# Expert gather stage: reordered waits ahead of the indirect row load on the Pool queue, with a small Pool instruction between them

A Trainium2 kernel in raw Bass, reviewed for correctness before it was run.

## The reference

~~~python
import math
import jax, jax.numpy as jnp
from jax import lax
import numpy as np
D_MODEL = 1024
BATCH = 1
SEQ = 1024
DEPTH = 1
DEC_BATCH = 8
DEC_SEQ = 1
PAST_LEN = 8192
PAGE_SIZE = 128
GDN_HEAD_DIM = 128
GDN_WIDTH = D_MODEL // 2
GDN_HEADS = GDN_WIDTH // GDN_HEAD_DIM
GDN_CHUNK = 64
CONV_WIDTH = 4
S5_CH_PER_GROUP = 16
S5_WIDTH = D_MODEL - GDN_WIDTH
S5_GROUPS = S5_WIDTH // S5_CH_PER_GROUP
S5_STATE = 64
MIX_WIDTH = GDN_WIDTH + S5_WIDTH
QKV_WIDTH = 3 * GDN_WIDTH
IN_COLS = QKV_WIDTH + GDN_WIDTH + 2 * GDN_HEADS + S5_WIDTH
N_EXPERTS = 16
N_EXPERT_GROUPS = 4
EXPERTS_PER_GROUP = N_EXPERTS // N_EXPERT_GROUPS
TOP_K = 2
D_EXPERT = 256
NORM_EPS = 1e-6
kernel_name = 'hymba_gdn_s5_grouped_moe_step'
def rms_norm(x, g):
    xf = x.astype(jnp.float32)
    y = xf * lax.rsqrt(jnp.mean(xf * xf, axis=-1, keepdims=True) + NORM_EPS)
    return (y * g.astype(jnp.float32)).astype(x.dtype)
def l2_normalize(x):
    return x * lax.rsqrt(jnp.sum(x * x, axis=-1, keepdims=True) + NORM_EPS)
def causal_short_conv(x, buf, w):
    L = x.shape[1]
    xp = jnp.concatenate([buf.astype(x.dtype), x], axis=1)
    y = xp[:, 0:L] * w[0]
    for i in range(1, CONV_WIDTH):
        y = y + xp[:, i:i + L] * w[i]
    return jax.nn.silu(y), xp[:, -(CONV_WIDTH - 1):]
def gdn_chunked(q, k, v, g, beta, s0):
    Bn, L, H, DK = q.shape
    C = min(GDN_CHUNK, L)
    pad = (-L) % C
    if pad:
        pw = ((0, 0), (0, pad), (0, 0), (0, 0))
        q, k, v = jnp.pad(q, pw), jnp.pad(k, pw), jnp.pad(v, pw)
        g, beta = jnp.pad(g, pw[:3]), jnp.pad(beta, pw[:3])
    N = (L + pad) // C
    def blocks(t):
        return jnp.moveaxis(t.reshape((Bn, N, C) + t.shape[2:]), 3, 2)
    q, k, v, g, beta = blocks(q), blocks(k), blocks(v), blocks(g), blocks(beta)
    G = jnp.cumsum(g, axis=-1)
    pos = jnp.arange(C)
    incl = pos[:, None] >= pos[None, :]
    strict = pos[:, None] > pos[None, :]
    decay = jnp.exp(jnp.where(incl, G[..., :, None] - G[..., None, :], -jnp.inf))
    kk = jnp.einsum('bnhid,bnhjd->bnhij', k, k)
    lmat = jnp.where(strict, beta[..., :, None] * kk * decay, 0.0)
    eG = jnp.exp(G)
    rhs = jnp.concatenate([(beta * eG)[..., None] * k, beta[..., None] * v], axis=-1)
    sol = lax.linalg.triangular_solve(lmat + jnp.eye(C, dtype=lmat.dtype), rhs,
                                      left_side=True, lower=True, unit_diagonal=True)
    w_blk, u0_blk = sol[..., :DK], sol[..., DK:]
    attn = jnp.einsum('bnhid,bnhjd->bnhij', q, k) * decay
    qg = q * eG[..., None]
    kd = k * jnp.exp(G[..., -1:] - G)[..., None]
    g_last = eG[..., -1]
    def step(s, xs):
        w_c, u0_c, qg_c, attn_c, kd_c, gl_c = xs
        u = u0_c - jnp.einsum('bhcd,bhde->bhce', w_c, s)
        o = jnp.einsum('bhcd,bhde->bhce', qg_c, s) + jnp.einsum('bhij,bhje->bhie', attn_c, u)
        s = gl_c[..., None, None] * s + jnp.einsum('bhcd,bhce->bhde', kd_c, u)
        return s, o
    xs = (w_blk, u0_blk, qg, attn, kd, g_last)
    xs = tuple(jnp.moveaxis(t, 1, 0) for t in xs)
    s_final, o = lax.scan(step, s0, xs)
    o = jnp.moveaxis(jnp.moveaxis(o, 0, 1), 2, 3).reshape(Bn, N * C, H, -1)[:, :L]
    return o, s_final
def s5_scan(u, x0, lam_re, lam_im, log_dt, b_re, b_im, c_re, c_im, d):
    f32 = jnp.float32
    Bn, L, _ = u.shape
    uf = u.astype(f32).reshape(Bn, L, S5_GROUPS, S5_CH_PER_GROUP)
    lam = lax.complex(lam_re.astype(f32), lam_im.astype(f32))
    dt = jnp.exp(log_dt.astype(f32))[:, None]
    lam_bar = jnp.exp(lam * dt)
    b = lax.complex(b_re.astype(f32), b_im.astype(f32))
    b_bar = ((lam_bar - 1) / lam)[..., None] * b
    bu = jnp.einsum('blgc,gpc->blgp', uf.astype(jnp.complex64), b_bar)
    bu = bu.at[:, 0].add(lam_bar * x0)
    a = jnp.broadcast_to(lam_bar, bu.shape)
    def combine(e1, e2):
        a1, b1 = e1
        a2, b2 = e2
        return a2 * a1, a2 * b1 + b2
    _, xs = lax.associative_scan(combine, (a, bu), axis=1)
    c = lax.complex(c_re.astype(f32), c_im.astype(f32))
    y = jnp.real(jnp.einsum('blgp,gcp->blgc', xs, c))
    y = y + d.astype(f32).reshape(S5_GROUPS, S5_CH_PER_GROUP) * uf
    return y.reshape(Bn, L, S5_WIDTH), xs[:, -1]
def hybrid_mixer(h, conv_buf, s_gdn, x0_s5, w_in, conv_w, a_log, dt_bias, gdn_norm_g,
                 lam_re, lam_im, log_dt, b_re, b_im, c_re, c_im, s5_d, glu_w, glu_b,
                 s5_norm_g, w_out):
    f32 = jnp.float32
    Bn, L, _ = h.shape
    proj = h @ w_in
    cuts = [QKV_WIDTH, QKV_WIDTH + GDN_WIDTH, QKV_WIDTH + GDN_WIDTH + GDN_HEADS,
            QKV_WIDTH + GDN_WIDTH + 2 * GDN_HEADS]
    qkv, z, beta_raw, alpha_raw, u = jnp.split(proj, cuts, axis=-1)
    qkv, new_buf = causal_short_conv(qkv, conv_buf, conv_w)
    q, k, v = jnp.split(qkv.astype(f32), 3, axis=-1)
    hs = (Bn, L, GDN_HEADS, GDN_HEAD_DIM)
    q = l2_normalize(q.reshape(hs)) * (GDN_HEAD_DIM ** -0.5)
    k = l2_normalize(k.reshape(hs))
    v = v.reshape(hs)
    beta = jax.nn.sigmoid(beta_raw.astype(f32))
    g = -jnp.exp(a_log.astype(f32)) * jax.nn.softplus(alpha_raw.astype(f32) + dt_bias.astype(f32))
    o, s_new = gdn_chunked(q, k, v, g, beta, s_gdn.astype(f32))
    o = rms_norm(o, gdn_norm_g) * jax.nn.silu(z.astype(f32).reshape(hs))
    o_a = o.reshape(Bn, L, GDN_WIDTH).astype(h.dtype)
    y, x_new = s5_scan(u, x0_s5, lam_re, lam_im, log_dt, b_re, b_im, c_re, c_im, s5_d)
    y = jax.nn.gelu(y).astype(h.dtype)
    y = y * jax.nn.sigmoid(y @ glu_w + glu_b)
    o_b = rms_norm(y, s5_norm_g)
    out = jnp.concatenate([o_a, o_b], axis=-1) @ w_out
    return out, new_buf, s_new, x_new
def grouped_moe(h, w_router, b_router, w_gate, w_up, w_down):
    Bn, L, D = h.shape
    t = h.reshape(-1, D)
    T = t.shape[0]
    scores = jax.nn.sigmoid((t @ w_router).astype(jnp.float32))
    sel = scores + b_router.astype(jnp.float32)
    grp_top = lax.top_k(sel.reshape(T, N_EXPERT_GROUPS, EXPERTS_PER_GROUP), TOP_K)[0]
    best_group = jnp.argmax(jnp.sum(grp_top, axis=-1), axis=-1)
    in_group = (jnp.arange(N_EXPERTS) // EXPERTS_PER_GROUP)[None, :] == best_group[:, None]
    _, idx = lax.top_k(jnp.where(in_group, sel, -jnp.inf), TOP_K)
    wts = jnp.take_along_axis(scores, idx, axis=-1)
    wts = wts / jnp.sum(wts, axis=-1, keepdims=True)
    combine = jnp.sum(jax.nn.one_hot(idx, N_EXPERTS, dtype=jnp.float32) * wts[..., None], axis=1)
    hg = jnp.einsum('td,edf->tef', t, w_gate)
    hu = jnp.einsum('td,edf->tef', t, w_up)
    act = jax.nn.silu(hg) * hu * combine[..., None].astype(t.dtype)
    out = jnp.einsum('tef,efd->td', act, w_down)
    return out.reshape(Bn, L, D)
def trunk(x, c, st_conv, st_gdn, st_re, st_im, norm1_g, norm2_g, w_ada, b_ada, w_in, conv_w,
          a_log, dt_bias, gdn_norm_g, s5_lambda_re, s5_lambda_im, s5_log_dt, s5_b_re, s5_b_im,
          s5_c_re, s5_c_im, s5_d, s5_glu_w, s5_glu_b, s5_norm_g, w_out, w_router, b_router,
          w_gate, w_up, w_down, final_g):
    f32 = jnp.float32
    bufs, gdns, res, ims = [], [], [], []
    for l in range(DEPTH):
        mod = (jax.nn.silu(c) @ w_ada[l] + b_ada[l])[:, None, :]
        sh1, sc1, gt1, sh2, sc2, gt2 = jnp.split(mod, 6, axis=-1)
        hn = rms_norm(x, norm1_g[l]) * (1 + sc1) + sh1
        x0 = lax.complex(st_re[l].astype(f32), st_im[l].astype(f32))
        mix, nb, ns, nx = hybrid_mixer(
            hn, st_conv[l], st_gdn[l], x0, w_in[l], conv_w[l], a_log[l], dt_bias[l],
            gdn_norm_g[l], s5_lambda_re[l], s5_lambda_im[l], s5_log_dt[l], s5_b_re[l],
            s5_b_im[l], s5_c_re[l], s5_c_im[l], s5_d[l], s5_glu_w[l], s5_glu_b[l],
            s5_norm_g[l], w_out[l])
        x = x + gt1 * mix
        hn = rms_norm(x, norm2_g[l]) * (1 + sc2) + sh2
        x = x + gt2 * grouped_moe(hn, w_router, b_router, w_gate[l], w_up[l], w_down[l])
        bufs.append(nb)
        gdns.append(ns)
        res.append(jnp.real(nx))
        ims.append(jnp.imag(nx))
    y = rms_norm(x, final_g)
    return y, jnp.stack(bufs), jnp.stack(gdns), jnp.stack(res), jnp.stack(ims)
def setup_inputs(seed: int = 0) -> dict:
    key = jax.random.key(seed)
    ks = iter(jax.random.split(key, 48))
    f32 = jnp.float32
    def nrm(shape, scale):
        return scale * jax.random.normal(next(ks), shape, f32)
    def unif(shape, lo, hi):
        return jax.random.uniform(next(ks), shape, f32, lo, hi)
    x_prompt = nrm((BATCH, SEQ, D_MODEL), 1.0)
    x_sample = nrm((DEC_BATCH, DEC_SEQ, D_MODEL), 1.0)
    c_prompt = nrm((BATCH, D_MODEL), 1.0)
    c_sample = nrm((DEC_BATCH, D_MODEL), 1.0)
    state_conv = nrm((DEPTH, DEC_BATCH, CONV_WIDTH - 1, QKV_WIDTH), 1.0)
    state_gdn = nrm((DEPTH, DEC_BATCH, GDN_HEADS, GDN_HEAD_DIM, GDN_HEAD_DIM), 0.3)
    state_s5_re = nrm((DEPTH, DEC_BATCH, S5_GROUPS, S5_STATE), 0.1)
    state_s5_im = nrm((DEPTH, DEC_BATCH, S5_GROUPS, S5_STATE), 0.1)
    norm1_g = 1.0 + nrm((DEPTH, D_MODEL), 0.02)
    norm2_g = 1.0 + nrm((DEPTH, D_MODEL), 0.02)
    w_ada = nrm((DEPTH, D_MODEL, 6 * D_MODEL), 0.2 * D_MODEL ** -0.5)
    b_ada = nrm((DEPTH, 6 * D_MODEL), 0.02)
    w_in = nrm((DEPTH, D_MODEL, IN_COLS), D_MODEL ** -0.5)
    conv_w = nrm((DEPTH, CONV_WIDTH, QKV_WIDTH), CONV_WIDTH ** -0.5)
    a_log = jnp.log(unif((DEPTH, GDN_HEADS), 1.0, 16.0))
    dt = jnp.exp(unif((DEPTH, GDN_HEADS), math.log(1e-3), math.log(1e-1)))
    dt_bias = dt + jnp.log(-jnp.expm1(-dt))
    gdn_norm_g = 1.0 + nrm((DEPTH, GDN_HEAD_DIM), 0.02)
    n = jnp.arange(S5_STATE, dtype=f32)
    s5_lambda_re = -0.5 + nrm((DEPTH, S5_GROUPS, S5_STATE), 0.01)
    s5_lambda_im = math.pi * n + nrm((DEPTH, S5_GROUPS, S5_STATE), 0.01)
    s5_log_dt = unif((DEPTH, S5_GROUPS), math.log(1e-3), math.log(1e-1))
    b_scale = (2 * S5_CH_PER_GROUP) ** -0.5
    s5_b_re = nrm((DEPTH, S5_GROUPS, S5_STATE, S5_CH_PER_GROUP), b_scale)
    s5_b_im = nrm((DEPTH, S5_GROUPS, S5_STATE, S5_CH_PER_GROUP), b_scale)
    c_scale = (2 * S5_STATE) ** -0.5
    s5_c_re = nrm((DEPTH, S5_GROUPS, S5_CH_PER_GROUP, S5_STATE), c_scale)
    s5_c_im = nrm((DEPTH, S5_GROUPS, S5_CH_PER_GROUP, S5_STATE), c_scale)
    s5_d = nrm((DEPTH, S5_WIDTH), 1.0)
    s5_glu_w = nrm((DEPTH, S5_WIDTH, S5_WIDTH), S5_WIDTH ** -0.5)
    s5_glu_b = nrm((DEPTH, S5_WIDTH), 0.02)
    s5_norm_g = 1.0 + nrm((DEPTH, S5_WIDTH), 0.02)
    w_out = nrm((DEPTH, MIX_WIDTH, D_MODEL), MIX_WIDTH ** -0.5)
    w_router = nrm((D_MODEL, N_EXPERTS), D_MODEL ** -0.5)
    b_router = nrm((N_EXPERTS,), 0.01)
    w_gate = nrm((DEPTH, N_EXPERTS, D_MODEL, D_EXPERT), D_MODEL ** -0.5)
    w_up = nrm((DEPTH, N_EXPERTS, D_MODEL, D_EXPERT), D_MODEL ** -0.5)
    w_down = nrm((DEPTH, N_EXPERTS, D_EXPERT, D_MODEL), D_EXPERT ** -0.5)
    final_g = 1.0 + nrm((D_MODEL,), 0.02)
    return {
        'x_prompt': x_prompt, 'x_sample': x_sample, 'c_prompt': c_prompt, 'c_sample': c_sample,
        'state_conv': state_conv, 'state_gdn': state_gdn,
        'state_s5_re': state_s5_re, 'state_s5_im': state_s5_im,
        'norm1_g': norm1_g, 'norm2_g': norm2_g, 'w_ada': w_ada, 'b_ada': b_ada,
        'w_in': w_in, 'conv_w': conv_w, 'a_log': a_log, 'dt_bias': dt_bias,
        'gdn_norm_g': gdn_norm_g, 's5_lambda_re': s5_lambda_re, 's5_lambda_im': s5_lambda_im,
        's5_log_dt': s5_log_dt, 's5_b_re': s5_b_re, 's5_b_im': s5_b_im,
        's5_c_re': s5_c_re, 's5_c_im': s5_c_im, 's5_d': s5_d,
        's5_glu_w': s5_glu_w, 's5_glu_b': s5_glu_b, 's5_norm_g': s5_norm_g,
        'w_out': w_out, 'w_router': w_router, 'b_router': b_router,
        'w_gate': w_gate, 'w_up': w_up, 'w_down': w_down, 'final_g': final_g,
    }
def reference(x_prompt, x_sample, c_prompt, c_sample, state_conv, state_gdn, state_s5_re,
              state_s5_im, norm1_g, norm2_g, w_ada, b_ada, w_in, conv_w, a_log, dt_bias,
              gdn_norm_g, s5_lambda_re, s5_lambda_im, s5_log_dt, s5_b_re, s5_b_im, s5_c_re,
              s5_c_im, s5_d, s5_glu_w, s5_glu_b, s5_norm_g, w_out, w_router, b_router,
              w_gate, w_up, w_down, final_g):
    weights = (norm1_g, norm2_g, w_ada, b_ada, w_in, conv_w, a_log, dt_bias, gdn_norm_g,
               s5_lambda_re, s5_lambda_im, s5_log_dt, s5_b_re, s5_b_im, s5_c_re, s5_c_im,
               s5_d, s5_glu_w, s5_glu_b, s5_norm_g, w_out, w_router, b_router,
               w_gate, w_up, w_down, final_g)
    bp = x_prompt.shape[0]
    zero_conv = jnp.zeros((DEPTH, bp, CONV_WIDTH - 1, QKV_WIDTH), x_prompt.dtype)
    zero_gdn = jnp.zeros((DEPTH, bp, GDN_HEADS, GDN_HEAD_DIM, GDN_HEAD_DIM), jnp.float32)
    zero_s5 = jnp.zeros((DEPTH, bp, S5_GROUPS, S5_STATE), jnp.float32)
    y_prompt, conv_p, gdn_p, s5re_p, s5im_p = trunk(
        x_prompt, c_prompt, zero_conv, zero_gdn, zero_s5, zero_s5, *weights)
    y_sample, conv_s, gdn_s, s5re_s, s5im_s = trunk(
        x_sample, c_sample, state_conv, state_gdn, state_s5_re, state_s5_im, *weights)
    return (y_prompt, y_sample, conv_p, gdn_p, s5re_p, s5im_p, conv_s, gdn_s, s5re_s, s5im_s)
_drawn_inputs = setup_inputs
def setup_inputs(seed=0):
    import zlib
    import numpy as np
    out = dict(_drawn_inputs(seed))
    spreads = {}
    factors = {'norm2_g': 6.088,
     'gdn_norm_g': 8.0,
     's5_lambda_re': 3.785,
     's5_c_re': 8.0,
     's5_c_im': 8.0,
     's5_glu_b': 8.0,
     's5_norm_g': 8.0,
     'b_router': 4.26,
     'final_g': 2.849}
    for name, (base, spread) in spreads.items():
        noise = np.random.default_rng([zlib.crc32(name.encode()), seed]).standard_normal(out[name].shape)
        drawn = base * np.exp(spread * noise) if base else spread * noise
        out[name] = __import__('jax').numpy.asarray(drawn.astype(out[name].dtype))
    for name, factor in factors.items():
        out[name] = (out[name] * factor).astype(out[name].dtype)
    return out
~~~

## The kernel before

This version passed the check below.

Parts that the change does not touch are left out, as marked.

~~~python
from contextlib import ExitStack
import concourse.bass as bass
from concourse import mybir
ALU = mybir.AluOpType
ACT = mybir.ActivationFunctionType
AX = mybir.AxisListType
F32 = mybir.dt.float32
I32 = mybir.dt.int32
U32 = mybir.dt.uint32
P = 128
D = 1024
KD = D // P
SEQ = 1024
NT = SEQ // P
DEC = 8
T = SEQ + DEC
HEADS = 4
GW = 512
QKV = 3 * GW
MQ = QKV // P
CW = 4
GROUPS = 32
CH = 16
ST = 64
LAGS = 8
NCH = SEQ // LAGS
EXPERTS = 16
FE = 256
EPS = 1e-6
SEG = T // 3
PI2 = 6.283185307179586
class Steps:
    def __init__(self, sem, at):
        self.sem, self.at, self.n = sem, at, 0
    def did(self, ins, name=None):
        ins.then_inc(self.sem, 1)
        self.n += 1
        if name is not None:
            self.at[name] = self.n
    def wait(self, eng, name):
        eng.wait_ge(self.sem, self.at.get(name, 1))
    def drain(self, eng):
        if self.n:
            eng.wait_ge(self.sem, self.n)
def emit(nc, A, O, marks):
    ctx = ExitStack()
    def sem(name):
        return ctx.enter_context(nc.semaphore(name))
    def steps(name):
        return Steps(sem(name), marks.setdefault(name, {}))
    def dram(name, shape, dt=F32):
        return nc.dram_tensor(name, shape, dt, kind="Internal").ap()
    with ctx:
        sb = lambda name, shape, dt=F32: ctx.enter_context(nc.sbuf_tensor(name, shape, dt))
        ps = [ctx.enter_context(nc.psum_tensor(f"bank{i}", [P, 512], F32)) for i in range(8)]
# ... lines 56 to 59 left out
        tail = sb("tail", [P, MQ, 3 + DEC])
        small = sb("small", [P, 64])
        cT = sb("cT", [P, KD, 9])
        B_ADA, N1G, N2G, CONVW, GNG, SNG = 0, 48, 56, 64, 112, 113
# ... lines 64 to 81 left out
        fsb = lambda name, shape, dt=F32: front.enter_context(nc.sbuf_tensor(name, shape, dt))
        loads1, x_land = sem("loads1"), sem("x_land")
        ada_land = [sem(f"ada_land{q}") for q in range(4)]
        pe, act, dve, pool = steps("s1_pe"), steps("s1_act"), steps("s1_dve"), steps("s1_pool")
        ada_in = fsb("ada_in", [P, 4, KD, 512])
        X = fsb("X", [P, 9, D])
# ... lines 88 to 100 left out
        with nc.Block() as block:
# ... lines 102 to 113 left out
            def _(a):
# ... lines 115 to 125 left out
                for i in range(9):
                    n = P if i < NT else DEC
                    act.drain(a)
                    act.did(a.activation(sq[0:n, :], X[0:n, i, :], ACT.Square, accum_out=small[0:n, i:i + 1]), "ss")
                dve.wait(a, "ms")
                act.did(a.activation(small[:, 10:19], small[:, 10:19], ACT.Sqrt), "rms")
                dve.wait(a, "A1_0")
                for i in range(NT):
# ... lines 134 to 184 left out
            def _(v):
                dve.did(v.memset(small[:, :], 1.0), "clear_ss")
                pe.wait(v, "vec")
                dve.did(v.tensor_copy(cT[:, :, :].rearrange("p k n -> p (k n)"), ps[7][:, 0:72]), "cT")
# ... lines 189 to 207 left out
                act.wait(v, "ss")
                dve.did(v.tensor_scalar(small[:, 10:19], small[:, 0:9], 1.0 / D, EPS, ALU.mult, ALU.add), "ms")
                act.wait(v, "rms")
                dve.did(v.reciprocal(small[:, 20:29], small[:, 10:19]))
                dve.drain(v)
                for i in range(9):
                    n = P if i < NT else DEC
                    dve.did(v.tensor_scalar(X[0:n, i, :], X[0:n, i, :], small[0:n, 20 + i:21 + i], None, ALU.mult), f"xs{i}")
                for half_ in range(2):
                    ks = slice(4 * half_, 4 * half_ + 4)
# ... lines 218 to 236 left out
        msb = lambda name, shape, dt=F32: mid.enter_context(nc.sbuf_tensor(name, shape, dt))
        V = msb("V", [P, GROUPS, LAGS, CH])
        Vd = msb("Vd", [DEC, GW])
        NG = 8
# ... lines 241 to 246 left out
        J = s5_room(P, P)
        LC = s5_room(P, 2, GROUPS, LAGS + 1)
        LB = s5_room(P, 2, GROUPS, LAGS)
        rho, ph = s5_room(P, GROUPS), s5_room(P, 2, GROUPS)
        s5 = {n: A["s5_" + n][0] for n in ("lambda_re", "lambda_im", "log_dt", "b_re", "b_im", "c_re", "c_im", "d")}
        ROUND = 12582912.0
        mid2 = ctx.enter_context(ExitStack())
        msb = lambda name, shape, dt=F32: mid2.enter_context(nc.sbuf_tensor(name, shape, dt))
        Z = msb("Z", [P, 9, GW])
# ... lines 256 to 264 left out
        w_ring = s2.enter_context(nc.sbuf_tensor("w_ring", [P, 2, KD, 512], F32))
        w_gates = s2.enter_context(nc.sbuf_tensor("w_gates", [P, KD, 8], F32))
        pre = s2.enter_context(nc.sbuf_tensor("pre", [P, 2, 3 + T], F32))
        convd = s2.enter_context(nc.sbuf_tensor("convd", [P, MQ, 3, DEC], F32))
        crows = s2.enter_context(nc.sbuf_tensor("crows", [3 * DEC, QKV], F32))
# ... lines 270 to 278 left out
        gate_rows = scratch(8, T)
        s5_land, s5_x0, s5_c = sem("s5_land"), sem("s5_x0"), sem("s5_c")
        w_in_v = A["w_in"][0].rearrange("(k p) n -> p k n", p=P)
        BIG = 1e30
        w_cols = [0, 512, 1024, QKV, QKV + GW + 8]
        w_land, w_first = [sem("w_in_a"), sem("w_in_b")], sem("w_first")
        gate_land, conv_land, conv_out = sem("gate_land"), sem("conv_land"), sem("conv_out")
        pe, act, dve, pool = steps("s2_pe"), steps("s2_act"), steps("s2_dve"), steps("s2_pool")
        with nc.Block() as block:
# ... lines 288 to 577 left out
        t3 = lambda name, shape: s3.enter_context(nc.sbuf_tensor(name, shape, F32))
# ... lines 579 to 588 left out
        R = t3("R", half)
        D0, D1 = t3("D0", half), t3("D1", half)
        L, N = t3("L", half), t3("N", half)
# ... lines 592 to 599 left out
        S = t3("S", [P, HEADS, P])
        zland = sem("zland")
        SLOTS = 2 * T // P + EXPERTS
        REGION = -(-T // P)
        BLOCKS = EXPERTS * REGION + 4
# ... lines 605 to 607 left out
        ids_zero, ids_clear = s3.enter_context(nc.sbuf_tensor("ids_zero", [P, BLOCKS], I32)), sem("ids_clear")
        hp_land, s_out = sem("hp_land"), sem("gdn_out")
        pe, act, dve, pool = steps("s3_pe"), steps("s3_act"), steps("s3_dve"), steps("s3_pool")
        def chunk(m, c):
            return qkvT[:, m, c * P:(c + 1) * P]
        with nc.Block() as block:
# ... lines 614 to 855 left out
            def _(v):
# ... lines 857 to 949 left out
                scan_s(NT - 1)
        ad = small[0:DEC, 32:36]
        s_in_land = sem("gdn_state_in")
        pe, act, dve, pool = steps("s3d_pe"), steps("s3d_act"), steps("s3d_dve"), steps("s3d_pool")
        hflat = hT[:, :, :].rearrange("p k t -> p (k t)")
# ... lines 955 to 965 left out
        with nc.Block() as block:
# ... lines 967 to 1040 left out
            def _(v):
# ... lines 1042 to 1077 left out
                squares(slice(0, NT), P, "ssq")
                dve.did(v.tensor_tensor(small[0:DEC, 36:40], ad, rn[0:DEC, NT, 4:8], ALU.mult))
                pe.wait(v, "kS")
                dve.drain(v)
                dve.did(v.tensor_tensor(heads(ud), heads(ps[3][0:DEC, :]), bc(small[0:DEC, 36:40], [DEC, HEADS, P]), ALU.mult))
                dve.drain(v)
                dve.did(v.tensor_tensor(ud, vd, ud, ALU.subtract))
# ... lines 1085 to 1106 left out
        t4 = lambda name, shape: s4.enter_context(nc.sbuf_tensor(name, shape, F32))
# ... lines 1108 to 1110 left out
        t4 = lambda name, shape: s4a.enter_context(nc.sbuf_tensor(name, shape, F32))
# ... lines 1112 to 1116 left out
        W = t4("W", [P, NG, LAGS, CH])
# ... lines 1118 to 1120 left out
        BM, BS = t4("BM", [P, NG, P]), t4("BS", [P, NG, P])
        Kt = t4("Kt", [CH, NG, LAGS, CH])
        TT = t4("TT", [P, NG, LAGS, CH])
        U = t4("U", [P, NG, P])
# ... lines 1125 to 1130 left out
        ada_col = [y1T[:, :, :].rearrange("p k n -> p (k n)")[:, 0:KD * 512].rearrange("p (k n) -> p k n", k=KD),
                   hT[:, 4:8, :].rearrange("p k n -> p (k n)")[:, 0:KD * 512].rearrange("p (k n) -> p k n", k=KD)]
        ada_col_land = [sem("ada_col_land0"), sem("ada_col_land1")]
        ada_row = z2[0:9, :, :].rearrange("p g n -> p (g n)")
        def load_ada(sp, c):
# ... lines 1136 to 1138 left out
        prow = t4("prow", [GROUPS, P])
        tt_land, s5_out = sem("tt_land"), sem("s5_out")
        pe, act, dve, pool = steps("s4_pe"), steps("s4_act"), steps("s4_dve"), steps("s4_pool")
        with nc.Block() as block:
# ... lines 1143 to 1404 left out
        b_r = sb("b_r", [P, EXPERTS])
        land6, rland = sem("land6"), sem("rland")
        s5s = ctx.enter_context(ExitStack())
        t5 = lambda name, shape: s5s.enter_context(nc.sbuf_tensor(name, shape, F32))
        glu_w, glu_b = t5("glu_w", [P, 4, GW]), t5("glu_b", [P, GW])
        G = t5("G", [P, 9, GW])
        gsq = t5("gsq", [P, GW])
        g_land = sem("glu_land")
        pe, act, dve = steps("s5_pe"), steps("s5_act"), steps("s5_dve")
        with nc.Block() as block:
# ... lines 1415 to 1450 left out
            def _(a):
# ... lines 1452 to 1455 left out
                for i in range(10):
# ... lines 1457 to 1460 left out
                    if i >= 1:
# ... lines 1462 to 1464 left out
                        act.drain(a)
                        act.did(a.activation(gsq[0:n, :], Yt[0:n, j, :], ACT.Square, accum_out=small[0:n, j:j + 1]), "ss")
                dve.wait(a, "ms")
                act.did(a.activation(small[:, 10:19], small[:, 10:19], ACT.Sqrt), "rms")
            @block.vector
            def _(v):
# ... lines 1471 to 1481 left out
                act.wait(v, "ss")
                dve.did(v.tensor_scalar(small[:, 10:19], small[:, 0:9], 1.0 / GW, EPS, ALU.mult, ALU.add), "ms")
                act.wait(v, "rms")
                dve.did(v.reciprocal(small[:, 20:29], small[:, 10:19]))
                dve.drain(v)
                for i in range(9):
                    n = P if i < NT else DEC
                    dve.did(v.tensor_scalar(Yt[0:n, i, :], Yt[0:n, i, :], small[0:n, 20 + i:21 + i], None, ALU.mult), f"n{i}")
                for i in range(9):
                    n = P if i < NT else DEC
# ... lines 1492 to 1497 left out
        t6 = lambda name, shape, dt=F32: s6.enter_context(nc.sbuf_tensor(name, shape, dt))
# ... lines 1499 to 1504 left out
        EE = [P, 9, EXPERTS]
# ... lines 1506 to 1509 left out
        wd_v = A["w_down"][0].rearrange("e (k p) d -> e p k d", p=P)
        gu_in, dn_in = ([sem(f"{n}_even"), sem(f"{n}_odd")] for n in ("gate_up_land", "down_land"))
        def load_gate_up(sp, e, b):
            for dst, src in ((wgu[:, b, :, 0:FE], wg_v), (wgu[:, b, :, FE:2 * FE], wu_v)):
# ... lines 1514 to 1516 left out
        ids, spot = r6(P, 9).bitcast(I32), r6(P, 9, 2).bitcast(U32)
        h2_out = sem("h2_out")
        lg, sel, oh1, oh2 = (r6(*EE) for _ in range(4))
        cnt, before = r6(*EE), r6(P, 10, EXPERTS)
# ... lines 1521 to 1534 left out
        ROUTED = ((0, 1, 2), (3, 4, 5), (6,), (7, 8))
        scat = sem("scat")
        pe, act, dve, pool = steps("s6_pe"), steps("s6_act"), steps("s6_dve"), steps("s6_pool")
        GT1, SH2, SC2, GT2 = 16, 24, 32, 40
        with nc.Block() as block:
# ... lines 1540 to 1641 left out
            def _(a):
# ... lines 1643 to 1658 left out
                for i in range(9):
# ... lines 1660 to 1663 left out
                    dve.wait(a, f"x1_{i}")
                    act.did(a.activation(H2[0:n, i, :], X2[0:n, i, :], ACT.Square, accum_out=small[0:n, i:i + 1]), f"ss{i}")
                    dve.wait(a, f"ms{i}")
                    act.did(a.activation(small[0:n, 10 + i:11 + i], small[0:n, 10 + i:11 + i], ACT.Sqrt), f"rms{i}")
                for i in (7, 8):
                    route_copy(i)
                    scores(i)
            @block.vector
            def _(v):
# ... lines 1673 to 1713 left out
                        tt(m_, m_, bc(rank_e[:, :], shape, 1), ALU.mult)
                        dve.drain(v)
                        dve.did(v.tensor_reduce(c1, m_, AX.X, ALU.max))
                        tt(oh, m_, bc(c1, shape), ALU.is_equal)
                        if oh is one:
                            dve.drain(v)
                            dve.did(v.scalar_tensor_tensor(out=sl, in0=oh, scalar=-2e30, in1=sl, op0=ALU.mult, op1=ALU.add))
                    tt(cnt[:, lo:hi, :], one, two, ALU.add)
                    if hi == 9:
                        dve.drain(v)
                        dve.did(v.tensor_scalar(cnt[:, NT, :], cnt[:, NT, :], valid[:, :], None, ALU.mult))
                    for i in range(lo, hi):
                        tt(before[:, i + 1, :], before[:, i, :], cnt[:, i, :], ALU.add, f"cnt{r}")
                def place(r):
                    lo, hi = ROUTED[r][0], ROUTED[r][-1] + 1
                    n = hi - lo
                    shape, m_, t_ = [P, n, EXPERTS], mk[:, lo:hi, :], tmp[:, lo:hi, :]
                    pe.wait(v, f"ranks{r}")
                    dve.did(v.tensor_tensor(t_, ps[7][:, 0:n * EXPERTS].rearrange("p (i e) -> p i e", e=EXPERTS), bc(ebase[:, :], shape, 1), ALU.add))
                    for j, oh in enumerate((oh1, oh2)):
                        tt(m_, oh[:, lo:hi, :], t_, ALU.mult)
                        dve.drain(v)
                        dve.did(v.tensor_reduce(col[:, 5 + j, lo:hi], m_, AX.X, ALU.add))
                    dve.drain(v)
                    dve.did(v.tensor_copy(spot[:, lo:hi, :], col[:, 5:7, lo:hi].rearrange("p n i -> p i n")), f"pos{r}")
                for i in range(9):
                    n = P if i < NT else DEC
                    row = rowsP if i < NT else rowsD
                    for half_ in range(2):
                        b, c0 = 2 * (i % 2) + half_, half_ * 512
                        if half_ == 1 and i in (4, 7, 8):
                            choose((4, 7, 8).index(i))
                        if half_ == 1 and i in (5, 8):
                            place((i - 5) // 3)
                        pe.wait(v, f"mix{i}_{half_}")
                        dve.did(v.tensor_tensor(H2[0:n, i, c0:c0 + 512], ps[b][0:n, :], row[0:n, 0, c0:c0 + 512], ALU.mult), f"mix{i}_{half_}")
                    tt(X2[0:n, i, :], X2[0:n, i, :], H2[0:n, i, :], ALU.add, f"x1_{i}")
                    act.wait(v, f"ss{i}")
                    dve.did(v.tensor_scalar(small[0:n, 10 + i:11 + i], small[0:n, i:i + 1], 1.0 / D, EPS, ALU.mult, ALU.add), f"ms{i}")
                    act.wait(v, f"rms{i}")
                    dve.did(v.reciprocal(small[0:n, 20 + i:21 + i], small[0:n, 10 + i:11 + i]))
                    dve.drain(v)
                    dve.did(v.scalar_tensor_tensor(out=H2[0:n, i, :], in0=X2[0:n, i, :], scalar=small[0:n, 20 + i:21 + i], in1=row[0:n, 1, :],
                                                   op0=ALU.mult, op1=ALU.mult))
                    tt(H2[0:n, i, :], H2[0:n, i, :], row[0:n, 2, :], ALU.add, f"H2_{i}")
                place(2)
                choose(3)
                place(3)
                b4 = lambda c: c.unsqueeze(2).to_broadcast(EE)
                pe.wait(v, "total")
                dve.did(v.tensor_copy(ex[:, 0, :], ps[5][:, 0:EXPERTS]))
                dve.drain(v)
                dve.did(v.tensor_scalar(ex[:, 0, :], ex[:, 0, :], 1.0 / P, 127.0 / P - 127.0 / 256, ALU.mult, ALU.add))
                dve.drain(v)
                dve.did(v.tensor_scalar(ex[:, 0, :], ex[:, 0, :], ROUND, -ROUND, ALU.add, ALU.add))
                dve.drain(v)
                dve.did(v.tensor_scalar(ex[:, 0, :], ex[:, 0, :], 1.0, None, ALU.max))
                dve.drain(v)
                dve.did(v.tensor_tensor_scan(ex[:, 1, :], ex[:, 3, :], ex[:, 0, :], 0.0, ALU.mult, ALU.add))
                tt(ex[:, 2, :], ex[:, 1, :], ex[:, 0, :], ALU.subtract)
                dve.drain(v)
                dve.did(v.tensor_copy(exp_t[:, 0:EXPERTS], ex[0:1, 2, :]))
                dve.drain(v)
                dve.did(v.tensor_scalar(ex[:, 4, :], ex[:, 0, :], -1.0, float(REGION), ALU.mult, ALU.add))
                dve.did(v.scalar_tensor_tensor(out=ex[:, 2, :], in0=ex[:, 2, :], scalar=float(P), in1=ebase[:, :], op0=ALU.mult, op1=ALU.subtract))
                tt(cmp_[:, :, :], bc(ex[:, 1, :], [P, S2_, EXPERTS], 1), sidx[:, :, :], ALU.is_le)
                dve.drain(v)
                dve.did(v.tensor_reduce(sidx[:, :, 2], cmp_[:, :, :], AX.X, ALU.add))
                tt(cmp_[:, :, :], cmp_[:, :, :], bc(ex[:, 4, :], [P, S2_, EXPERTS], 1), ALU.mult)
                dve.drain(v)
                dve.did(v.tensor_reduce(sidx[:, :, 1], cmp_[:, :, :], AX.X, ALU.add))
                tt(sidx[0:1, :, 1:2], sidx[0:1, :, 1:2], sidx[0:1, :, 0:1], ALU.add)
                dve.drain(v)
                dve.did(v.tensor_scalar(slot_t[:, :, 3:4], sidx[0:1, :, 1:2], float(BLOCKS - 1), None, ALU.min))
                dve.did(v.tensor_copy(sidx[:, :, 0], sidx[:, :, 2]))
                dve.drain(v)
                dve.did(v.tensor_scalar(sidx[:, :, 0], sidx[:, :, 0], float(EXPERTS - 1), None, ALU.min))
                dve.drain(v)
                e_, half_e, par = (x[0:1, :, 0:1] for x in (sidx, cmp_, sidx[:, :, 1:2]))
                def ts(out, x, c1, c2):
                    dve.drain(v)
                    dve.did(v.tensor_scalar(out, x, c1, c2, ALU.mult, ALU.add))
                ts(half_e, e_, 0.5, -0.25)
                dve.drain(v)
                dve.did(v.tensor_scalar(half_e, half_e, ROUND, -ROUND, ALU.add, ALU.add))
                dve.drain(v)
                dve.did(v.scalar_tensor_tensor(out=par, in0=half_e, scalar=-2.0, in1=e_, op0=ALU.mult, op1=ALU.add))
                tt(e_, half_e, par, ALU.add)
                dve.drain(v)
                dve.did(v.tensor_copy(slot_t[:, :, 0:1], par))
                ts(slot_t[:, :, 1:2], half_e, 16.0, 16.0)
                dve.drain(v)
                dve.did(v.tensor_scalar(e_, e_, 1.0, 16.0, ALU.max, ALU.mult))
                dve.drain(v)
                dve.did(v.tensor_copy(slot_t[:, :, 2:3], e_))
                ts(ex[0:1, 3, 0:1], ex[0:1, 1, EXPERTS - 1:EXPERTS], 0.5, 0.25)
                dve.drain(v)
                dve.did(v.tensor_scalar(ex[0:1, 3, 0:1], ex[0:1, 3, 0:1], ROUND, -ROUND, ALU.add, ALU.add))
                dve.drain(v)
                dve.did(v.tensor_copy(exp_t[:, EXPERTS:EXPERTS + 1], ex[0:1, 3, 0:1]))
                ts(exp_t[:, EXPERTS + 1:EXPERTS + 2], ex[0:1, 3, 0:1], 1.0, -1.0)
                ts(exp_t[:, EXPERTS + 2:EXPERTS + 3], ex[0:1, 3, 0:1], 2.0, -1.0)
                dve.at["slots"] = dve.n
                tt(sel[:, :, :], tmp[:, :, :], bc(ex[:, 2, :], EE, 1), ALU.add)
                for n, oh in enumerate((oh1, oh2)):
                    tt(mk[:, :, :], oh[:, :, :], sel[:, :, :], ALU.mult)
                    dve.drain(v)
                    dve.did(v.tensor_reduce(col[:, 5 + n, :], mk[:, :, :], AX.X, ALU.add))
                dve.drain(v)
                dve.did(v.tensor_copy(pos[:, :, :], col[:, 5:7, :].rearrange("p n i -> p i n")))
                for n, oh in enumerate((oh1, oh2)):
                    tt(tmp[:, :, :], oh[:, :, :], lg[:, :, :], ALU.mult)
                    dve.drain(v)
                    dve.did(v.tensor_reduce(col[:, 2 + n, :], tmp[:, :, :], AX.X, ALU.add))
                tt(col[:, 4, :], col[:, 2, :], col[:, 3, :], ALU.add)
                dve.drain(v)
                dve.did(v.reciprocal(col[:, 4, :], col[:, 4, :]))
                for n in range(2):
                    tt(combine[:, :, n], col[:, 2 + n, :], col[:, 4, :], ALU.mult)
        s6.close()
        s7 = ctx.enter_context(ExitStack())
        t7 = lambda name, shape, dt=F32: s7.enter_context(nc.sbuf_tensor(name, shape, dt))
        xin = [t7(f"xin{p}", [P, D]) for p in range(2)]
        xT = [t7(f"xT{p}", [P, KD, P]) for p in range(2)]
        sg = [t7(f"sg{p}", [P, FE]) for p in range(2)]
        hh_ = [t7(f"hh{p}", [P, FE]) for p in range(2)]
        aT = [t7(f"aT{p}", [P, 2, P]) for p in range(2)]
        yo = [t7(f"yo{p}", [P, D]) for p in range(2)]
        who = [t7(f"who{p}", [P, 1], I32) for p in range(2)]
        who_in = [sem(f"who_in{p}") for p in range(2)]
        x_in, y_out = ([sem(f"{n}{p}") for p in range(2)] for n in ("x_in", "y_out"))
        y_half, xT_half = sem("y_half"), sem("xT_half")
        xT_ps, xT_sb, gu_ps, silu_sb, h_sb, aT_ps, aT_sb, dn_ps, y_sb = (sem(n) for n in (
            "xT_ps", "xT_sb", "gu_ps", "silu_sb", "h_sb", "aT_ps", "aT_sb", "dn_ps", "y_sb"))
        ids_v, ys_v = (x.rearrange("(s p) d -> s p d", p=P) for x in (ids_d, ys_d))
        PAIRS = SLOTS // 2
        def pairs(eng, body, tail=None):
            used = eng.value_load(exp_t[0:1, EXPERTS:EXPERTS + 1], min_val=EXPERTS // 2, max_val=PAIRS)
            body(0)
            with eng.Fori(1, PAIRS) as it:
                with eng.If(it < used):
                    body(it)
            if tail is not None:
                tail(*(eng.value_load(exp_t[0:1, EXPERTS + n:EXPERTS + n + 1], min_val=n * EXPERTS // 2 - 1, max_val=n * PAIRS - 1) for n in (1, 2)))
        with nc.Block() as block:
            @block.sync
            def _(sp):
                with sp.Fori(1, EXPERTS // 2) as it:
                    for b in range(2):
                        done = sp.value_load(exp_t[0:1, bass.ds(it * 2 + (b - 1), 1)], min_val=1, max_val=SLOTS)
                        sp.wait_ge(gu_ps, done)
                        load_gate_up(sp, it * 2 + b, b)
                        sp.wait_ge(dn_ps, done)
                        load_down(sp, it * 2 + b, b)
            @block.gpsimd
            def _(g):
                def list_in(s, p):
                    at = g.value_load(slot_t[0:1, bass.ds(s, 1), 3], min_val=0, max_val=BLOCKS - 1)
                    g.dma_start(who[p][:, :], ids_v[bass.ds(at, 1)].rearrange("o p d -> p (o d)")).then_inc(who_in[p], 16)
                def load(it, p):
                    g.wait_ge(scat, 16 * 18)
                    g.wait_ge(who_in[p], it * 16 + 16)
                    g.indirect_dma_start(xin[p][:, :], None, h2_d, bass.IndirectOffsetOnAxis(ap=who[p][:, 0:1], axis=0)).then_inc(x_in[p], 16)
                def body(it):
                    if isinstance(it, int):
                        load(0, 1)
                    else:
                        g.wait_ge(xT_ps, it * 2)
                        load(it, 1)
                    g.wait_ge(xT_ps, it * 2 + 1)
                    list_in(it * 2 + 2, 0)
                    load(it + 1, 0)
                    g.wait_ge(x_in[1], it * 16 + 16)
                    list_in(it * 2 + 3, 1)
                list_in(0, 0)
                list_in(1, 1)
                load(0, 0)
                pairs(g, body)
            @block.tensor
            def _(t):
                def buffer(s):
                    return (t.value_load(slot_t[0:1, bass.ds(s, 1), 0], min_val=0, max_val=1),
                            *(t.value_load(slot_t[0:1, bass.ds(s, 1), n], min_val=0, max_val=16 * EXPERTS // 2) for n in (1, 2)))
                def transposes(it, p, s):
                    t.wait_ge(x_in[p], (it + 1) * 16)
                    if not (isinstance(s, int) and s == 0):
                        t.wait_ge(xT_sb, s)
                    for k in range(KD):
                        mm = t.transpose(ps[k // 4][:, (k % 4) * P:(k % 4 + 1) * P], xin[p][:, k * P:(k + 1) * P], ident[:, :])
                    mm.then_inc(xT_ps, 1)
                def act_transposes(p, s):
                    t.wait_ge(h_sb, s + 1)
                    for k in range(2):
                        mm = t.transpose(ps[4][:, k * P:(k + 1) * P], hh_[p][:, k * P:(k + 1) * P], ident[:, :])
                    mm.then_inc(aT_ps, 1)
                def down(p, s):
                    buf, even, odd = buffer(s)
                    t.wait_ge(aT_sb, s + 1)
                    t.wait_ge(dn_in[0], even)
                    t.wait_ge(dn_in[1], odd)
                    if not (isinstance(s, int) and s == 0):
                        t.wait_ge(y_sb, s)
                    for half_ in range(2):
                        for k in range(2):
                            mm = t.matmul(ps[5 + half_][:, :], aT[p][:, k, :],
                                          wdn[:, bass.ds(buf, 1), k, half_ * 512:(half_ + 1) * 512].rearrange("p o n -> p (o n)"),
                                          start=(k == 0), stop=(k == 1))
                    mm.then_inc(dn_ps, 1)
                def body(it):
                    for p in range(2):
                        s = it * 2 + p
                        static = isinstance(it, int)
                        buf, even, odd = buffer(s)
                        t.wait_ge(xT_sb, s + 1)
                        t.wait_ge(gu_in[0], even * 2)
                        t.wait_ge(gu_in[1], odd * 2)
                        if not (static and s < 2):
                            t.wait_ge(h_sb, s - 1)
                        for k in range(KD):
                            mm = t.matmul(ps[2 + p][:, :], xT[p][:, k, :], wgu[:, bass.ds(buf, 1), k, :].rearrange("p o n -> p (o n)"),
                                          start=(k == 0), stop=(k == KD - 1))
                        mm.then_inc(gu_ps, 1)
                        if not (static and s == 0):
                            act_transposes(1 - p, s - 1)
                        transposes(it + p, 1 - p, s + 1)
                        if not (static and s == 0):
                            down(1 - p, s - 1)
                def tail(it, s):
                    act_transposes(1, s)
                    down(1, s)
                transposes(0, 0, 0)
                pairs(t, body, tail)
            @block.scalar
            def _(a):
                def out(it, p, s):
                    a.wait_ge(dn_ps, s + 1)
                    if not (isinstance(it, int) and it == 0):
                        a.wait_ge(y_out[p], it * 16)
                    a.activation(yo[p][:, 0:512], ps[5][:, :], ACT.Copy).then_inc(y_half, 1)
                    a.activation(yo[p][:, 512:D], ps[6][:, :], ACT.Copy).then_inc(y_sb, 1)
                    a.wait_ge(y_half, s + 1)
                    a.wait_ge(y_sb, s + 1)
                    a.dma_start(ys_v[bass.ds(s, 1)].rearrange("o p d -> (o p) d"), yo[p][:, :]).then_inc(y_out[p], 16)
                def body(it):
                    for p in range(2):
                        s = it * 2 + p
                        static = isinstance(it, int)
                        a.wait_ge(gu_ps, s + 1)
                        if not (static and s < 2):
                            a.wait_ge(h_sb, s - 1)
                        a.activation(sg[p][:, :], ps[2 + p][:, 0:FE], ACT.Silu).then_inc(silu_sb, 1)
                        if not (static and s == 0):
                            out(it - 1 + p, 1 - p, s - 1)
                def tail(it, s):
                    out(it, 1, s)
                    for p in range(2):
                        a.wait_ge(y_out[p], it * 16 + 16)
                        a.activation(sg[p][:, 0:1], sg[p][:, 0:1], ACT.Copy).then_inc(silu_sb, 1)
                pairs(a, body, tail)
            @block.vector
            def _(v):
                def x_copy(p, s):
                    v.wait_ge(xT_ps, s + 1)
                    if not (isinstance(s, int) and s < 2):
                        v.wait_ge(gu_ps, s - 1)
                    v.tensor_copy(xT[p][:, 0:4, :].rearrange("p k n -> p (k n)"), ps[0][:, :]).then_inc(xT_half, 1)
                    v.wait_ge(xT_half, s + 1)
                    v.tensor_copy(xT[p][:, 4:8, :].rearrange("p k n -> p (k n)"), ps[1][:, :]).then_inc(xT_sb, 1)
                def body(it):
                    for p in range(2):
                        s = it * 2 + p
                        static = isinstance(it, int)
                        v.wait_ge(silu_sb, s + 1)
                        if not (static and s < 2):
                            v.wait_ge(aT_ps, s - 1)
                        v.tensor_tensor(hh_[p][:, :], sg[p][:, :], ps[2 + p][:, FE:2 * FE], ALU.mult).then_inc(h_sb, 1)
                        if not (static and s == 0):
                            a_copy(1 - p, s - 1, None if static and s < 3 else s - 2)
                        x_copy(1 - p, s + 1)
                def a_copy(p, s, down_done):
                    v.wait_ge(aT_ps, s + 1)
                    if down_done is not None:
                        v.wait_ge(dn_ps, down_done)
                    v.tensor_copy(aT[p][:, :, :].rearrange("p k n -> p (k n)"), ps[4][:, 0:FE]).then_inc(aT_sb, 1)
                x_copy(0, 0)
                pairs(v, body, lambda it, s: a_copy(1, s, it * 2))
        s7.close()
        s8 = ctx.enter_context(ExitStack())
        t8 = lambda name, shape: s8.enter_context(nc.sbuf_tensor(name, shape, F32))
        gt2P, gt2D, fg = t8("gt2P", [P, D]), Yt[0:DEC, 0:2, :].rearrange("p i n -> p (i n)"), t8("fg", [P, D])
        ya = t8("ya", [P, 3, 2, D])
        sq8 = hT[:, :, :].rearrange("p k t -> p (k t)")[:, 0:2 * D].rearrange("p (b d) -> p b d", b=2)
        sqj = hT[:, :, :].rearrange("p k t -> p (k t)")[:, 2 * D:3 * D]
        yn = V[:, :, :, :].rearrange("p g k c -> p (g k c)")[:, 0:2 * D].rearrange("p (b d) -> p b d", b=2)
        fland, ygot, y_fin = sem("fland"), [sem(f"ygot{n}") for n in range(3)], [sem(f"y_fin{n}") for n in range(2)]
        pe, act, dve = steps("s8_pe"), steps("s8_act"), steps("s8_dve")
        with nc.Block() as block:
# ... lines 2011 to 2038 left out
            def _(a):
# ... lines 2040 to 2052 left out
                for i in range(11):
                    if i < 9:
                        n = P if i < NT else DEC
                        dve.wait(a, f"x{i}")
                        act.drain(a)
                        act.did(a.activation(sqj[0:n, :], X2[0:n, i, :], ACT.Square, accum_out=small[0:n, i:i + 1]), f"ss{i}")
                        if i + 2 < 9:
                            scaled(i + 2)
                    if 1 <= i < 10:
                        n = P if i - 1 < NT else DEC
                        dve.wait(a, f"ms{i - 1}")
                        act.did(a.activation(small[0:n, 9 + i:10 + i], small[0:n, 9 + i:10 + i], ACT.Sqrt), f"rms{i - 1}")
                    if i >= 2:
                        j = i - 2
                        n = P if j < NT else DEC
                        dve.wait(a, f"inv{j}")
                        if j >= 2:
                            a.wait_ge(y_fin[j % 2], 16 * (j // 2))
                        act.did(a.activation(yn[0:n, j % 2, :], X2[0:n, j, :], ACT.Copy, scale=small[0:n, 20 + j:21 + j]), f"xn{j}")
            @block.vector
            def _(v):
                act.wait(v, "gt2")
                v.wait_ge(fland, 16)
                for i in range(12):
# ... lines 2077 to 2087 left out
                    if 1 <= i < 10:
                        m = P if i - 1 < NT else DEC
                        act.wait(v, f"ss{i - 1}")
                        dve.did(v.tensor_scalar(small[0:m, 9 + i:10 + i], small[0:m, i - 1:i], 1.0 / D, EPS, ALU.mult, ALU.add), f"ms{i - 1}")
                    if 2 <= i < 11:
                        m = P if i - 2 < NT else DEC
                        act.wait(v, f"rms{i - 2}")
                        dve.did(v.reciprocal(small[0:m, 18 + i:19 + i], small[0:m, 8 + i:9 + i]), f"inv{i - 2}")
                    if i >= 3:
                        j = i - 3
# ... lines 2098 to 2100 left out
_INS = ["x_prompt", "x_sample", "c_prompt", "c_sample", "state_conv", "state_gdn", "state_s5_re", "state_s5_im",
# ... lines 2102 to 2104 left out
_OUTS = [("y_p", (1, SEQ, D)), ("y_s", (DEC, 1, D)), ("conv_p", (1, 1, CW - 1, QKV)), ("gdn_p", (1, 1, HEADS, P, P)),
         ("re_p", (1, 1, GROUPS, ST)), ("im_p", (1, 1, GROUPS, ST)), ("conv_s", (1, DEC, CW - 1, QKV)),
         ("gdn_s", (1, DEC, HEADS, P, P)), ("re_s", (1, DEC, GROUPS, ST)), ("im_s", (1, DEC, GROUPS, ST))]
def program(new_core, shapes):
    marks = {}
    for _ in range(2):
        nc = new_core()
        A = {n: nc.dram_tensor("in_" + n, shape, F32, kind="ExternalInput").ap() for n, shape in shapes}
        O = {n: nc.dram_tensor("out_" + n, shape, F32, kind="ExternalOutput").ap() for n, shape in _OUTS}
# ... lines 2114 to 2125 left out
~~~

## The change

Before each indirect gather of token rows, the Pool engine now waits first for the slot's list of row numbers and only then for the scatter count. A one-element Pool multiply carries the list wait and signals a per-buffer semaphore, so the trip-dependent wait sits on an engine instruction of its own. The gather follows behind a constant wait. The multiply squares a spare cell of `small` that holds 1.0, so no value changes.

~~~diff
--- before.py
+++ after.py
@@ -1840,8 +1840,9 @@
         aT = [t7(f"aT{p}", [P, 2, P]) for p in range(2)]
         yo = [t7(f"yo{p}", [P, D]) for p in range(2)]
         who = [t7(f"who{p}", [P, 1], I32) for p in range(2)]
         who_in = [sem(f"who_in{p}") for p in range(2)]
+        tick, ticks = small[0:1, 40:42], [sem(f"tick{p}") for p in range(2)]
         x_in, y_out = ([sem(f"{n}{p}") for p in range(2)] for n in ("x_in", "y_out"))
         y_half, xT_half = sem("y_half"), sem("xT_half")
         xT_ps, xT_sb, gu_ps, silu_sb, h_sb, aT_ps, aT_sb, dn_ps, y_sb = (sem(n) for n in (
             "xT_ps", "xT_sb", "gu_ps", "silu_sb", "h_sb", "aT_ps", "aT_sb", "dn_ps", "y_sb"))
@@ -1870,10 +1871,11 @@
                 def list_in(s, p):
                     at = g.value_load(slot_t[0:1, bass.ds(s, 1), 3], min_val=0, max_val=BLOCKS - 1)
                     g.dma_start(who[p][:, :], ids_v[bass.ds(at, 1)].rearrange("o p d -> p (o d)")).then_inc(who_in[p], 16)
                 def load(it, p):
+                    g.wait_ge(who_in[p], it * 16 + 16)
+                    g.tensor_tensor(tick[:, p:p + 1], tick[:, p:p + 1], tick[:, p:p + 1], ALU.mult).then_inc(ticks[p], 1)
                     g.wait_ge(scat, 16 * 18)
-                    g.wait_ge(who_in[p], it * 16 + 16)
                     g.indirect_dma_start(xin[p][:, :], None, h2_d, bass.IndirectOffsetOnAxis(ap=who[p][:, 0:1], axis=0)).then_inc(x_in[p], 16)
                 def body(it):
                     if isinstance(it, int):
                         load(0, 1)
~~~

## The check

The check is the build for the chip, then a run in the instruction-level simulator with its race detector on. The run must end, and the outputs must be finite and agree with the reference within bounds. The ways it can end:

A. it passes
B. a data race: two accesses to the same memory (SBUF, PSUM or DRAM) that nothing orders, a PSUM bank conflict among them
C. a semaphore race: a wait that different increments can meet, or an increment or clear that is not ordered with a wait and can change what the wait sees
D. deadlock or hang: instructions wait on each other for ever, whether the build finds the cycle, the simulator stops, or the run times out
E. NaN or inf turns up in an output or on the way
F. wrong values: finite, but they differ from the reference by more than the check allows
G. a read of memory that was never written or still holds another tile's data, or an access out of bounds
H. the build refuses the kernel: no space, an operand or instruction that the hardware rules do not allow, or a check of the builder such as low-precision accumulation
I. the chip stops the program with an error

## The review, before the run

The change touches `load` on gpsimd, two spare cells of `small`, and two new semaphores. The rest of the expert pipeline is as it was.

**Wait order and deadlock.** `who_in[p]` is raised by `list_in`, which the same queue issues earlier. `list_in(0, 0)` and `list_in(1, 1)` precede `load(0, 0)`, and inside `body` each `list_in` precedes the `load` that uses it. `scat` was already waited for here at the same constant, `16 * 18`. Both waits still precede the gather, so swapping them closes no cycle.

**Gather operands.** `who[p]` is still protected by `g.wait_ge(who_in[p], it * 16 + 16)`, which the queue passes before the DMA issues. `who[0]` is rewritten only after `g.wait_ge(xT_ps, it * 2 + 1)`, and `who[1]` only after `x_in[1]` has landed. `xin` reuse still goes through `xT_ps`. Safe.

**Semaphores.** `ticks[p]` is incremented and never waited on, so no wait can be met wrongly. The `sem(` and `steps(` calls in view come to roughly 90, far below 256.

**Values and initialisation.** `v.memset(small[:, :], 1.0)` writes columns 40 and 41. The visible users of `small` take 0:9, 10:19, 20:29, 32:36 and 36:40. 1.0 times 1.0 stays 1.0 over any number of trips. If an omitted line left another value there, repeated squaring could overflow.

**Build.** A [1, 1] fp32 `tensor_tensor` on Pool, SBUF to SBUF and in place, is legal. PSUM is not involved.

**The tick cells across trips.** This place deserves the least trust. The instruction is `g.tensor_tensor(tick[:, p:p + 1], tick[:, p:p + 1], tick[:, p:p + 1], ALU.mult).then_inc(ticks[p], 1)`. It reads and writes the same cell at every call with the same `p`.

For `p = 0`, the first call is `load(0, 0)` and the second is `load(it + 1, 0)` in the static `body(0)`. With `used` at least 8, tick 0 runs at least 9 times and tick 1 at least 8. Each call must see its predecessor's write complete, which makes it both read-after-write and write-after-write.

- A tick signals that it has finished through `ticks[p]`, and nothing waits on either of these two semaphores.
- The waits between two ticks are `scat`, `who_in`, `xT_ps` and `x_in`. They follow DMAs and PE work. The gather issued after a tick does not wait for that tick, so a chain through `x_in` and `xT_ps` proves only that it was issued.

What remains is program order on one engine. The rest of the kernel does not rely on that on its Vector and Scalar queues. The Vector queue calls `dve.drain(v)` before dependent instructions. The Scalar queue calls `act.drain(a)` before each rewrite of its `sq` scratch. `x_copy` even waits on `xT_half` between two copies on one engine. A detector that needs those waits should report the second tick against the first.

The counter-argument is that both ticks use partition 0. The Trainium skill's GPSIMD Engine Reference says that a Q7 core starts an instruction after finishing its share of the previous one, and warns only about reads of another core's partitions. If the detector models that, the accesses are ordered and the kernel passes. A wait such as `g.wait_ge(ticks[p], it)` before the multiply would remove the doubt.

Chances: A 32%, B 58%, C 3%, D 2%, E 1%, F 1%, G 1%, H 1%, I 1%.

Forecast: B

## The result

The version failed with a data race.

~~~text
RaceCondition: Single-core race (core 0)
READ(small) without proper synchronization with prior op WRITE(small) which is Pool instruction #333, but this READ is only synchronized with Pool instructions through #330.
Prior Instruction I-7717 :  PL TensorTensor wait:S[who_in0]>=16 out=[dt.float32@small_set+40:[[64, 1], [1, 1]]] in=[dt.float32@small_set+40:[[64, 1], [1, 1]], dt.float32@small_set+40:[[64, 1], [1, 1]]] op=AluOpType.mult  update:S[tick0]++1
Current Instruction I-7753 :  PL TensorTensor wait:S[who_in0]>=32 out=[dt.float32@small_set+40:[[64, 1], [1, 1]]] in=[dt.float32@small_set+40:[[64, 1], [1, 1]], dt.float32@small_set+40:[[64, 1], [1, 1]]] op=AluOpType.mult  update:S[tick0]++1
~~~

## The repair

A later version passed the same check. Against the failing version:

~~~diff
--- before.py
+++ after.py
@@ -1835,19 +1835,19 @@
         t7 = lambda name, shape, dt=F32: s7.enter_context(nc.sbuf_tensor(name, shape, dt))
         xin = [t7(f"xin{p}", [P, D]) for p in range(2)]
         xT = [t7(f"xT{p}", [P, KD, P]) for p in range(2)]
         sg = [t7(f"sg{p}", [P, FE]) for p in range(2)]
         hh_ = [t7(f"hh{p}", [P, FE]) for p in range(2)]
         aT = [t7(f"aT{p}", [P, 2, P]) for p in range(2)]
         yo = [t7(f"yo{p}", [P, D]) for p in range(2)]
         who = [t7(f"who{p}", [P, 1], I32) for p in range(2)]
         who_in = [sem(f"who_in{p}") for p in range(2)]
-        tick, ticks = small[0:1, 40:42], [sem(f"tick{p}") for p in range(2)]
+        listed = sem("listed")
         x_in, y_out = ([sem(f"{n}{p}") for p in range(2)] for n in ("x_in", "y_out"))
         y_half, xT_half = sem("y_half"), sem("xT_half")
         xT_ps, xT_sb, gu_ps, silu_sb, h_sb, aT_ps, aT_sb, dn_ps, y_sb = (sem(n) for n in (
             "xT_ps", "xT_sb", "gu_ps", "silu_sb", "h_sb", "aT_ps", "aT_sb", "dn_ps", "y_sb"))
         ids_v, ys_v = (x.rearrange("(s p) d -> s p d", p=P) for x in (ids_d, ys_d))
         PAIRS = SLOTS // 2
         def pairs(eng, body, tail=None):
             used = eng.value_load(exp_t[0:1, EXPERTS:EXPERTS + 1], min_val=EXPERTS // 2, max_val=PAIRS)
             body(0)
@@ -1867,19 +1867,19 @@
                         sp.wait_ge(dn_ps, done)
                         load_down(sp, it * 2 + b, b)
             @block.gpsimd
             def _(g):
                 def list_in(s, p):
                     at = g.value_load(slot_t[0:1, bass.ds(s, 1), 3], min_val=0, max_val=BLOCKS - 1)
                     g.dma_start(who[p][:, :], ids_v[bass.ds(at, 1)].rearrange("o p d -> p (o d)")).then_inc(who_in[p], 16)
                 def load(it, p):
                     g.wait_ge(who_in[p], it * 16 + 16)
-                    g.tensor_tensor(tick[:, p:p + 1], tick[:, p:p + 1], tick[:, p:p + 1], ALU.mult).then_inc(ticks[p], 1)
+                    g.sem_inc(listed, 1)
                     g.wait_ge(scat, 16 * 18)
                     g.indirect_dma_start(xin[p][:, :], None, h2_d, bass.IndirectOffsetOnAxis(ap=who[p][:, 0:1], axis=0)).then_inc(x_in[p], 16)
                 def body(it):
                     if isinstance(it, int):
                         load(0, 1)
                     else:
                         g.wait_ge(xT_ps, it * 2)
                         load(it, 1)
                     g.wait_ge(xT_ps, it * 2 + 1)
~~~

## Why

**The fault.** The change adds this line to `load` on the Pool queue:

`g.tensor_tensor(tick[:, p:p + 1], tick[:, p:p + 1], tick[:, p:p + 1], ALU.mult).then_inc(ticks[p], 1)`

`tick` is `small[0:1, 40:42]`. Each call with the same `p` therefore reads the one cell that the previous call with that `p` wrote. A multiply signals that it has finished by its increment of `ticks[p]`, and no line waits on `ticks`.

**The two instructions in the message.** Both name `small` at offset 40, which is `p = 0`. The wait in `load` is `g.wait_ge(who_in[p], it * 16 + 16)`.

- The prior instruction carries `S[who_in0]>=16`, so `it` is 0. That is `load(0, 0)`, called just before `pairs(g, body)`.
- The current instruction carries `S[who_in0]>=32`, so `it` is 1. That is `load(it + 1, 0)` in the static `body(0)`. The second use of the cell is already the failing one.

**What lies between them.** After `load(0, 0)` the queue runs the `value_load` in `pairs`, then `load(0, 1)`, which touches column 41. Then come `g.wait_ge(xT_ps, it * 2 + 1)`, `list_in(it * 2 + 2, 0)` and the second tick's own wait on `who_in[0]`.

- The `xT_ps` wait does depend on an earlier Pool action. PE raises it after `x_in[0]`, which the gather issued in `load(0, 0)` raises.
- That gather was issued after the first multiply but never waited for it. Its landing proves only that the multiply had been issued.
- The `who_in[0]` value of 32 is reached when the second list DMA for `who[0]` lands, and neither list DMA waits for the multiply.

The message states the result: the write is Pool instruction #333, and the read is synchronised only through #330. Program order on one queue did not count as completion. The message reports the read against the write. The write over the write has the same gap but is not reported separately.

**The repair.** It removes `tick` and `ticks` and replaces the multiply with `g.sem_inc(listed, 1)`. That instruction has no memory operand, so there is no cell left to read or rewrite, and the race goes with it. This cures the fault, because the multiply's value served nothing visible: 1.0 squared stays 1.0, and no other line in view reads columns 40 and 41.

The order of the two waits in `load`, `who_in` before `scat`, is the same in the failing and the passing version, so that order alone does not make the check fail. Having one `listed` in place of two `ticks` is immaterial, since neither is waited on.

**Another repair.** `g.wait_ge(ticks[p], it)` before the multiply would order each call behind its predecessor, since `load(it, p)` follows exactly `it` earlier ticks of that buffer. This was not run.

**Not settled.** The message does not say which instruction #330 is. It also does not show column 41 failing, although `load(it, 1)` has the same form; only one report is shown.

## On a chip

Nothing shown points to harm on a chip: every multiply writes 1.0 over 1.0 as far as the visible lines go, so even a stale read would give the same value. The Trainium skill's GPSIMD Engine Reference measures stale reads only where a different core wrote the partitions, while here both accesses are on partition 0 and so on one core; whether that core's own write has landed before its next read is not stated.

## The review in hindsight

The review was right, in both the letter and the place. The deciding step was to list the waits between two ticks and ask what each one proves: "The gather issued after a tick does not wait for that tick, so a chain through `x_in` and `xT_ps` proves only that it was issued." The tool's "#333" against "through #330" bears this out, and the pair it reports is the first and second call for `p = 0`, as the review counted them.

The review also read the rest of the kernel as evidence about the checker. `dve.drain(v)` and `act.drain(a)` guard accesses that follow one another on a single engine, and the wait on `xT_half` makes the first copy finish before the second starts.

Its counter-argument, that one Pool core serves partition 0 in order, was a fair doubt about the hardware. The run shows only that the detector does not accept it for this pair.

## What to carry to other kernels

When a small instruction is added only to carry a wait or a signal, check its operands like any others: an in-place operation on a scratch cell depends on its own previous run. Ask which semaphore proves that the earlier run finished; an increment that nobody waits on proves nothing, and neither does the completion of a DMA that was merely issued after it. If the instruction's value is not needed, consider one without a memory operand, as the passing version does with `sem_inc`. Semaphore operations run on the sequencer, so such an increment, without a wait on those instructions or an explicit drain before it, is not proof that earlier engine instructions on that queue have finished; here nothing waits on it.
